# A change to a kernel

A Trainium2 kernel in Tile. Each change is traced through the code before it is run; then its result is given, and at the end why.

## The inputs

From the reference program:

~~~python
D_MODEL = 1024
BATCH = 1
SEQ = 256
DEPTH = 2
HGRN_HEADS = 8
HGRN_EXPAND = 128
HGRN_VDIM = 128
HGRN_KEY_WIDTH = HGRN_HEADS * HGRN_EXPAND
HGRN_VAL_WIDTH = HGRN_HEADS * HGRN_VDIM
HGRN_SCALE = HGRN_EXPAND ** -0.5
CHUNK = 64
F_MIN = 1e-6
CONV_CH = D_MODEL
CONV_K = 3
D_FF = 2816
N_EXPERTS = 8
TOP_K = 2
EPS = 1e-6
N_DENSE = (DEPTH + 1) // 2
N_MOE = DEPTH // 2
IN_SPLITS = (HGRN_KEY_WIDTH, HGRN_KEY_WIDTH, HGRN_VAL_WIDTH, HGRN_VAL_WIDTH,
             CONV_CH, CONV_CH, CONV_CH, D_MODEL, D_MODEL)
IN_WIDTH = sum(IN_SPLITS)
kernel_name = "hgrn2_shortconv_gated_merge_moe"
_drawn_inputs = setup_inputs
def setup_inputs(seed: int = 0) -> dict:
    key = jax.random.key(seed)
    ks = jax.random.split(key, 20)
    nrm = lambda k, shape, fan_in: jax.random.normal(k, shape, jnp.float32) * (fan_in ** -0.5)
    gain = lambda k, shape: 1.0 + 0.05 * jax.random.normal(k, shape, jnp.float32)
    return {
        "x": jax.random.normal(ks[0], (BATCH, SEQ, D_MODEL), jnp.float32),
        "w_in": nrm(ks[1], (DEPTH, D_MODEL, IN_WIDTH), D_MODEL),
        "lower_bounds": 0.1 * jax.random.normal(ks[2], (DEPTH, HGRN_KEY_WIDTH), jnp.float32),
        "hgrn_norm_w": gain(ks[3], (DEPTH, HGRN_VDIM)),
        "conv_w": nrm(ks[4], (DEPTH, CONV_K, CONV_CH), CONV_K),
        "w_proj_hgrn": nrm(ks[5], (DEPTH, HGRN_VAL_WIDTH, D_MODEL), HGRN_VAL_WIDTH),
        "w_proj_conv": nrm(ks[6], (DEPTH, CONV_CH, D_MODEL), CONV_CH),
        "w_out": nrm(ks[7], (DEPTH, D_MODEL, D_MODEL), D_MODEL),
        "norm_mix": gain(ks[8], (DEPTH, D_MODEL)),
        "norm_ffn": gain(ks[9], (DEPTH, D_MODEL)),
        "dense_w1": nrm(ks[10], (N_DENSE, D_MODEL, D_FF), D_MODEL),
        "dense_w3": nrm(ks[11], (N_DENSE, D_MODEL, D_FF), D_MODEL),
        "dense_w2": nrm(ks[12], (N_DENSE, D_FF, D_MODEL), D_FF),
        "router_w": nrm(ks[13], (N_MOE, D_MODEL, N_EXPERTS), D_MODEL),
        "expert_w1": nrm(ks[14], (N_MOE, N_EXPERTS, D_MODEL, D_FF), D_MODEL),
        "expert_w3": nrm(ks[15], (N_MOE, N_EXPERTS, D_MODEL, D_FF), D_MODEL),
        "expert_w2": nrm(ks[16], (N_MOE, N_EXPERTS, D_FF, D_MODEL), D_FF),
        "final_norm": gain(ks[17], (D_MODEL,)),
    }
def setup_inputs(seed=0):
    import zlib
    import numpy as np
    out = dict(_drawn_inputs(seed))
    spreads = {}
    factors = {'lower_bounds': 4.987}
    for name, (base, spread) in spreads.items():
        noise = np.random.default_rng([zlib.crc32(name.encode()), seed]).standard_normal(out[name].shape)
        drawn = base * np.exp(spread * noise) if base else spread * noise
        out[name] = __import__('jax').numpy.asarray(drawn.astype(out[name].dtype))
    for name, factor in factors.items():
        out[name] = (out[name] * factor).astype(out[name].dtype)
    return out
~~~

## The kernel

This version passes the check below. Parts that the changes do not touch are left out, as marked.

~~~python
from contextlib import ExitStack, nullcontext
import concourse.bass as bass
import concourse.tile as tile
from concourse import mybir
from concourse._compat import with_exitstack
from concourse.masks import make_identity
F32 = mybir.dt.float32
F32R = mybir.dt.float32r
I32 = mybir.dt.int32
AF = mybir.ActivationFunctionType
ALU = mybir.AluOpType
AX = mybir.AxisListType
D = 1024
KT = D // 128
S = 256
TT = S // 128
H = 8
NL = 2
FF = 2816
NE = 8
EPS = 1e-6
F_MIN = 1e-6
QSCALE = 128 ** -0.5
FCH = [(c, min(512, FF - c)) for c in range(0, FF, 512)]
@with_exitstack
def trunk_kernel(ctx: ExitStack, tc: tile.TileContext, x, w_in, lower_bounds, hgrn_norm_w, conv_w,
# ... lines 27 to 29 left out
    PS = bass.MemoryType.PSUM
    consts = ctx.enter_context(tc.tile_pool(name="consts", bufs=1))
    raws = ctx.enter_context(tc.tile_pool(name="raws", bufs=4))
    his = ctx.enter_context(tc.tile_pool(name="his", bufs=3))
    los = ctx.enter_context(tc.tile_pool(name="los", bufs=2))
    big = ctx.enter_context(tc.tile_pool(name="big", bufs=1))
    small = ctx.enter_context(tc.tile_pool(name="small", bufs=2))
    psum = ctx.enter_context(tc.tile_pool(name="psum", bufs=2, space=PS))
    def bc_row(ap1d, n):
        return bass.AP(tensor=ap1d.tensor, offset=ap1d.offset, ap=[[0, 128], [1, n]])
    def split(src, hi, lo):
        nc.scalar.activation(hi, src, AF.Copy)
        nc.vector.tensor_tensor(lo, src, hi.bitcast(F32), op=ALU.subtract)
    ring = {"raw": [None], "lo": [None], "once": [], "n": {"raw": 0, "lo": 0}, "fine": 0, "order": []}
    def from_ring(kind, pool, shape, dt):
        if kind == "raw" and ring["once"]:
            tag = ring["once"].pop(0)
        else:
            slots_ = ring[kind]
            tag = slots_[ring["n"][kind] % len(slots_)]
            ring["n"][kind] += 1
        if tag is None:
            return pool.tile(shape, dt, tag=kind, name="w" + kind)
        return big.tile(shape, dt, tag=tag, name="w" + kind)
    def wload(src2d, k0, nk, c0, ncol):
# ... lines 55 to 57 left out
        hi = his.tile([128, nk, ncol], F32R, tag="hi", name="whi")
# ... lines 59 to 70 left out
    def behind(ins):
        return nullcontext() if ins is None else tc.issue_after(ins.ins)
    def ORDER(a, d):
        return [(None, None), (None, None), (None, d), (a, d)]
    beside = []
    def tick():
        while beside:
            try:
                next(beside[0])
                return
            except StopIteration:
                beside.pop(0)
    def flush(left=0):
        while len(beside) > left:
            tick()
    def mm_cols(src2d, c0, ncol, hh, hl, after={}):
        nct = ncol // 128
        ps = psum.tile([128, nct, S], F32, tag="mm", name="psb")
# ... lines 89 to 109 left out
    def mm_toks(src2d, c0, hh, hl, after={}):
        ps = psum.tile([128, TT, 512], F32, tag="mm", name="psa")
        for half in range(2):
            wh, wl = wload(src2d, half * 4, 4, c0, 512)
            for k in range(4):
                kt = half * 4 + k
                for t in range(TT):
# ... lines 117 to 119 left out
                    nc.tensor.matmul(o, hh[:, kt, ts], wl[:, k, :], start=False, stop=False)
                    nc.tensor.matmul(o, hl[:, kt, ts], wh[:, k, :], start=False, stop=kt == KT - 1)
                for step in after.get(kt, ()):
                    step()
            tick()
        return ps
    xt = consts.tile([128, TT, D], F32, name="xt")
    xsrc = x[0].rearrange("(t p) d -> p t d", p=128)
    prow = consts.tile([104, 128], F32, name="prow")
    nc.sync.dma_start(xt[:, 0, :], xsrc[:, 0, :])
    nc.sync.dma_start(xt[:, 1, :], xsrc[:, 1, :])
    LB, CONV, MIX, FFN_, FIN = 0, 16, 64, 80, 96
    nc.sync.dma_start(prow[LB:CONV, :], lower_bounds.rearrange("l (h k) -> (l h) k", k=128))
    nc.sync.dma_start(prow[CONV:MIX, :], conv_w.rearrange("l j (c p) -> (l j c) p", p=128))
    nc.sync.dma_start(prow[MIX:FFN_, :], norm_mix.rearrange("l (c p) -> (l c) p", p=128))
    nc.sync.dma_start(prow[FFN_:FIN, :], norm_ffn.rearrange("l (c p) -> (l c) p", p=128))
    nc.sync.dma_start(prow[FIN:104, :], final_norm.rearrange("(c p) -> c p", p=128))
    ident = consts.tile([128, 128], F32, name="ident")
    make_identity(nc, ident)
    mhalf = consts.tile([128, 2 * H], F32, name="mhalf")
    nc.vector.memset(mhalf, -0.5)
    msq = consts.tile([128, 2, TT], F32, name="msq")
    rstd = consts.tile([128, TT], F32, name="rstd")
    def square(t, dh, junk):
        cs = slice(dh * 512, dh * 512 + 512)
        nc.scalar.activation(junk[:, t, cs], xt[:, t, cs], AF.Square, scale=1.0 / 32,
                             accum_out=msq[:, dh, t:t + 1])
    def make_rstd():
        nc.vector.scalar_tensor_tensor(rstd, msq[:, 0, :], EPS, msq[:, 1, :], op0=ALU.add, op1=ALU.add)
        nc.gpsimd.tensor_tensor(rstd, rstd, mhalf[:, 0:TT], op=ALU.pow)
    def big8(tag, shape, dt=F32):
        return big.tile(shape, dt, tag=tag, name=tag)
    junk0 = big8("tokA", [128, TT, D])
    for t in range(TT):
        for dh in range(2):
            square(t, dh, junk0)
    pcp = psum.tile([128, 512], F32, tag="o", name="pcp")
    nc.tensor.transpose(pcp[:, 0:104], prow, ident[0:104, 0:104])
    pcol = consts.tile([128, 104], F32, name="pcol")
    nc.vector.tensor_copy(pcol, pcp[:, 0:104])
    def to_cols(src, tags):
        hh, hl = (big8(tag, [128, KT, S], F32R) for tag in tags)
        for j in range(KT // 2):
            ps = transposed(src, j)
            split(ps, hh[:, 2 * j:2 * j + 2, :], hl[:, 2 * j:2 * j + 2, :])
        return hh, hl
    def transposed(src, j):
        ps = psum.tile([128, 2, S], F32, tag="so"[j % 2], name="pst")
        for i in range(2):
            kt = 2 * j + i
            for t in range(TT):
                nc.tensor.transpose(ps[:, i, t * 128:t * 128 + 128], src[:, t, kt * 128:kt * 128 + 128], ident)
        return ps
    def scaled_split(src, wcol, hi, lo):
        nc.scalar.activation(hi, src, AF.Copy, scale=wcol)
        return nc.vector.scalar_tensor_tensor(lo, src, wcol, hi.bitcast(F32), op0=ALU.mult, op1=ALU.subtract)
    cur = {}
    def cols(w, half):
        if half == 0:
            cur["x"] = [big8(tag, [128, KT, S], F32R) for tag in ("hlA", "hlB")]
        hh, hl = cur["x"]
        for j in range(half * 2, half * 2 + 2):
            ps = transposed(xt, j)
            for i in range(2):
                kt = 2 * j + i
                scaled_split(ps[:, i, :], pcol[:, w + kt:w + kt + 1], hh[:, kt, :], hl[:, kt, :])
    rbc = consts.tile([128, S], F32, name="rbc")
    def make_rbc():
        make_rstd()
        dg = big.tile([128, S], F32, tag="st00", name="dg")
        for t in range(TT):
            nc.vector.tensor_scalar(dg[:, t * 128:t * 128 + 128], ident, rstd[:, t:t + 1], None, op0=ALU.mult)
        ps = psum.tile([128, S], F32, tag="o", name="prb")
        nc.tensor.matmul(ps, ones, dg, start=True, stop=True)
        nc.vector.tensor_copy(rbc, ps)
    def by_rbc(out, src):
        n = src.shape[1]
        return nc.vector.tensor_tensor(out, src, rbc[:, None, :].to_broadcast([128, n, S]), op=ALU.mult)
    ones = consts.tile([128, 128], F32, name="ones")
    nc.gpsimd.memset(ones, 1.0)
    cols(MIX, 0)
    cols(MIX, 1)
    make_rbc()
    lb = consts.tile([128, NL, H], F32, name="lb")
    om = consts.tile([128, NL, H], F32, name="om")
    l0, l1 = pcol[:, 0:8], pcol[:, 8:16]
    sm = consts.tile([128, 6, H], F32, name="sm")
    mx, e0, e1, sinv, s0, s1 = (sm[:, i, :] for i in range(6))
    nc.vector.tensor_tensor(mx, l0, l1, op=ALU.max)
    nc.vector.tensor_tensor(e0, l0, mx, op=ALU.subtract)
    nc.vector.tensor_tensor(e1, l1, mx, op=ALU.subtract)
    nc.scalar.activation(sm[:, 1:3, :], sm[:, 1:3, :], AF.Exp)
    nc.vector.tensor_tensor(sinv, e0, e1, op=ALU.add)
    nc.vector.reciprocal(sinv, sinv)
    nc.vector.tensor_tensor(s0, e0, sinv, op=ALU.mult)
    nc.vector.tensor_tensor(s1, e1, sinv, op=ALU.mult)
    nc.vector.tensor_tensor(lb[:, 0, :], s0, s0, op=ALU.subtract)
    nc.vector.tensor_tensor(lb[:, 1, :], s0, s1, op=ALU.add)
    nc.vector.tensor_tensor(lb[:, 1, :], lb[:, 1, :], s0, op=ALU.subtract)
    nc.vector.tensor_scalar(om, lb, -1.0, 1.0, op0=ALU.mult, op1=ALU.add)
    lt = consts.tile([128, NE, NE], F32, name="lt")
    nc.gpsimd.memset(lt, 1.0)
    nc.gpsimd.affine_select(out=lt, in_=lt, pattern=[[1, NE], [-1, NE]], compare_op=ALU.is_ge,
                            fill=0.0, base=-1, channel_multiplier=0)
    up = consts.tile([128, 128], F32, name="up")
    nc.gpsimd.memset(up, 1.0)
    nc.gpsimd.affine_select(out=up, in_=up, pattern=[[1, 128]], compare_op=ALU.is_ge, fill=0.0,
                            base=-1, channel_multiplier=-1)
    iota = consts.tile([128, 128], F32, name="iota")
    nc.gpsimd.iota(iota, pattern=[[1, 128]], base=0, channel_multiplier=0,
                   allow_small_or_imprecise_dtypes=True)
    wbf = consts.tile([128, D], F32, name="wbf")
    nc.gpsimd.dma_start(wbf, bc_row(final_norm, D))
    bmask = consts.tile([128, 32, 4], F32, name="bmask")
    nc.gpsimd.memset(bmask, 1.0)
    nc.gpsimd.affine_select(out=bmask, in_=bmask, pattern=[[-4, 32], [0, 4]], compare_op=ALU.is_ge,
                            fill=0.0, base=0, channel_multiplier=1)
    nc.gpsimd.affine_select(out=bmask, in_=bmask, pattern=[[4, 32], [1, 4]], compare_op=ALU.is_ge,
                            fill=0.0, base=0, channel_multiplier=-1)
    levels = [4, 8, 16, 32, 64]
    masks = {}
    for m in levels[:3]:
        mk = consts.tile([128, 64 // m, m], F32, name=f"mask{m}")
        nc.gpsimd.memset(mk, 1.0)
        nc.gpsimd.affine_select(out=mk, in_=mk, pattern=[[-2 * m, 64 // m], [0, m]],
                                compare_op=ALU.is_ge, fill=0.0, base=0, channel_multiplier=1)
        nc.gpsimd.affine_select(out=mk, in_=mk, pattern=[[2 * m, 64 // m], [0, m]],
                                compare_op=ALU.is_ge, fill=0.0, base=m - 1, channel_multiplier=-1)
        masks[m] = mk
    def scores(fc, kk, qq, st):
        mul = lambda o, a, b: nc.vector.tensor_tensor(o, a, b, op=ALU.mult)
        rc = big8("bu", [128, 2, 1024])
        for g in range(2):
            fl, kf, qf = (a[g].rearrange("p h t -> p (h t)") for a in (fc, kk, qq))
# ... lines 254 to 266 left out
            for t in range(TT):
                ts = slice(t * 128, t * 128 + 128)
                ps = psum.tile([128, 4, 128], F32, tag="s", name="psd")
                for i in range(4):
                    nc.tensor.matmul(ps[:, i, :], kk[g][:, i, ts], qq[g][:, i, ts], start=i == 0, stop=True,
                                     skip_group_check=True)
                for i in range(4):
                    nc.vector.copy_predicated(st[g][t][:, i, :].rearrange("p (b r) -> p b r", r=4),
                                              bmask.bitcast(I32),
                                              ps[:, i, :].rearrange("p (b r) -> p b r", r=4))
            mul(k4, k4, f4[:, :, 3:4].to_broadcast([128, 256, 4]))
            mul(q4, q4, f4[:, :, 0:1].to_broadcast([128, 256, 4]))
            mul(f4[:, :, 0:1], f4[:, :, 0:1], f4[:, :, 3:4])
            yield
            for m in levels:
                nb = 64 // m
                for t in range(TT):
                    ps = psum.tile([128, 4, nb, m], F32, tag="s", name="psl")
                    qv = qq[g][:, :, t * 128:t * 128 + 128].rearrange("p h (b r) -> p h b r", r=2 * m)
                    sv = st[g][t].rearrange("p h (b r) -> p h b r", r=2 * m)
                    if m >= 32:
                        for b in range(nb):
                            rows = slice(2 * m * b, 2 * m * b + m)
                            for i in range(4):
                                nc.tensor.matmul(ps[rows, i, b, :], kk[g][:, i, t * 128 + 2 * m * b:t * 128 + 2 * m * b + m],
                                                 qv[:, i, b, m:2 * m], start=i == 0, stop=True,
                                                 skip_group_check=True)
                            nc.scalar.activation(sv[rows, :, b, m:2 * m], ps[rows, :, b, :], AF.Copy)
                        continue
                    for i in range(4):
                        nc.tensor.matmul(ps[:, i], kk[g][:, i, t * 128:t * 128 + 128],
                                         qv[:, i, :, m:2 * m], start=i == 0, stop=True,
                                         skip_group_check=True)
                    for i in range(4):
                        nc.vector.copy_predicated(sv[:, i, :, m:2 * m], masks[m].bitcast(I32), ps[:, i])
                n2 = 1024 // (2 * m)
                tv, kv, qv = (a.rearrange("p (b r) -> p b r", r=2 * m) for a in (fl, kf, qf))
                ta, tb = tv[:, :, 0:1], tv[:, :, m:m + 1]
                mul(kv[:, :, 0:m], kv[:, :, 0:m], tb.to_broadcast([128, n2, m]))
                mul(qv[:, :, m:2 * m], qv[:, :, m:2 * m], ta.to_broadcast([128, n2, m]))
                if m < 64:
                    mul(ta, ta, tb)
                yield
            ps = psum.tile([128, 4, 128], F32, tag="s", name="psx")
            for i in range(4):
                nc.tensor.matmul(ps[:, i, :], kk[g][:, i, 0:128], qq[g][:, i, 128:256], start=i == 0, stop=True,
                                 skip_group_check=True)
            nc.scalar.activation(st[g][2], ps, AF.Copy)
            yield
    def readout(st, v, gw, on):
        oss = small.tile([128, TT * H], F32, tag="oss", name="oss")
        orr = small.tile([128, TT * H], F32, tag="orr", name="orr")
        for t in range(TT):
            for g in range(2):
                ps = psum.tile([128, 4, 128], F32, tag="o", name="pso")
                for i in range(4):
                    hs = slice((g * 4 + i) * 128, (g * 4 + i) * 128 + 128)
                    if t == 0:
                        nc.tensor.matmul(ps[:, i, :], st[g][0][:, i, :], v[:, 0, hs], start=i == 0,
                                         stop=True, skip_group_check=True)
                    else:
                        nc.tensor.matmul(ps[:, i, :], st[g][2][:, i, :], v[:, 0, hs], start=i == 0,
                                         stop=False, skip_group_check=True)
                        nc.tensor.matmul(ps[:, i, :], st[g][1][:, i, :], v[:, 1, hs], start=False,
                                         stop=True, skip_group_check=True)
                c0 = t * H + g * 4
                for i in range(4):
                    hs = slice((g * 4 + i) * 128, (g * 4 + i) * 128 + 128)
                    nc.scalar.activation(on[:, t, hs], ps[:, i, :], AF.Square,
                                         accum_out=oss[:, c0 + i:c0 + i + 1])
                r = orr[:, c0:c0 + 4]
                nc.vector.tensor_scalar(r, oss[:, c0:c0 + 4], 1.0 / 128, EPS, op0=ALU.mult, op1=ALU.add)
                nc.gpsimd.tensor_tensor(r, r, mhalf[:, 0:4], op=ALU.pow)
                yield
                for i in range(4):
                    hs = slice((g * 4 + i) * 128, (g * 4 + i) * 128 + 128)
                    nc.vector.scalar_tensor_tensor(on[:, t, hs], ps[:, i, :], orr[:, c0 + i:c0 + i + 1],
                                                   gw[:, t, hs], op0=ALU.mult, op1=ALU.mult)
    moe_ps, last = {}, {}
    def route_start(l):
        rw = consts.tile([128, KT, NE], F32, name="rw")
# ... lines 348 to 356 left out
        moe_ps["pl"] = psum.tile([128, TT, NE], F32, tag="o", name="pl")
        for name in ("lg", "rank", "sel", "posm"):
            moe_ps[name] = consts.tile([128, TT, NE], F32, name=name)
        moe_ps["pp"] = psum.tile([128, 3, NE], F32, tag="o", name="pp")
    def route_cols(t, half):
        ks, ts = slice(half * 4, half * 4 + 4), slice(t * 128, t * 128 + 128)
        ps = psum.tile([128, 4, 128], F32, tag="s", name="pst")
        for i in range(4):
            kt = half * 4 + i
            nc.tensor.transpose(ps[:, i, :], xt[:, t, kt * 128:kt * 128 + 128], ident)
        return nc.scalar.activation(moe_ps["hc"][:, ks, ts], ps, AF.Copy)
    def route_logits(t, half):
        ts = slice(t * 128, t * 128 + 128)
        for kt in range(half * 4, half * 4 + 4):
            nc.tensor.matmul(moe_ps["pl"][:, t, :], moe_ps["hc"][:, kt, ts], moe_ps["rw"][:, kt, :],
                             start=kt == 0 and t == 0, stop=kt == KT - 1, skip_group_check=True)
    def route_rows(t, half):
        xw, hh, hl = (moe_ps[n] for n in ("xw", "hh", "hl"))
        cs = slice(half * 512, half * 512 + 512)
        nc.vector.tensor_tensor(xw[:, t, cs], xt[:, t, cs], moe_ps["wb"][:, cs], op=ALU.mult)
        split(xw[:, t, cs], hh[:, t, cs], hl[:, t, cs])
# ... lines 378 to 390 left out
    def route_slots(t):
        sel, posm, pp = (moe_ps[n][:, t] for n in ("sel", "posm", "pp"))
        nc.tensor.matmul(pp, up, sel, start=t == 0, stop=t == 1, skip_group_check=True)
        if t == 0:
            nc.tensor.matmul(moe_ps["pp"][:, 1], ones, sel, start=False, stop=False, skip_group_check=True)
        nc.vector.scalar_tensor_tensor(posm, pp, 1.0, sel, op0=ALU.add, op1=ALU.mult)
    def mixer(l):
# ... lines 398 to 425 left out
        st = [[big.tile([128, 4, 128], F32, tag=f"st{g}{p}", name="st") for p in range(3)]
# ... lines 427 to 437 left out
        hw = small.tile([128, 128], F32, tag="hw", name="hw", bufs=1)
# ... lines 439 to 453 left out
        on = big8("tokA", [128, TT, D])
        beside.append(readout(st, v, gw, on))
        bu = big8("bu", [128, KT, S])
# ... lines 457 to 498 left out
        for g in range(2):
            def done(t, src):
                cs = slice(g * 512, g * 512 + 512)
                nc.vector.tensor_tensor(xt[:, t, cs], xt[:, t, cs], src, op=ALU.add)
                if l % 2 == 1 and t == g == 1:
                    last["cols"] = route_cols(1, 1)
                with behind(last.get("cols")):
                    square(t, g, junk)
            if g == 0:
# ... lines 508 to 516 left out
            psg = [psum.tile([128, 512], F32, tag="mm", name="psa") for _ in range(TT)]
# ... lines 518 to 520 left out
            for t in range(TT):
                for kt in range(KT):
                    wh, wl = (a[:, kt % 4, :] for a in parts[kt // 4])
                    ts = slice(t * 128, t * 128 + 128)
                    o = psg[t]
                    nc.tensor.matmul(o, mh[:, kt, ts], wh, start=kt == 0, stop=False)
                    nc.tensor.matmul(o, mh[:, kt, ts], wl, start=False, stop=False)
                    nc.tensor.matmul(o, ml[:, kt, ts], wh, start=False, stop=kt == KT - 1)
                    for step, *args in PLAN.get(t * KT + kt, ()):
                        step(*args)
                done(t, psg[t])
        if l % 2 == 1:
            route_slots(0)
            route_logits(1, 1)
            last["sel"] = route_rank(1)
    PLAN = {5: [(route_cols, 0, 0)], 6: [(route_cols, 1, 0)], 8: [(route_logits, 0, 0), (route_rows, 0, 0)],
            9: [(route_logits, 1, 0), (route_rows, 1, 0)], 11: [(route_cols, 0, 1)],
            13: [(route_logits, 0, 1), (route_rank, 0), (route_rows, 0, 1)]}
    def dense(l):
# ... lines 540 to 542 left out
        j = l // 2
        pend = None
        ys = []
        def load(c0, n, d0, dn):
            return wload(dense_w2[j], c0 // 128, n // 128, d0, dn)
        def down(c0, n, ah, al, w, dh, cs):
            nt = n // 128
            for k in range(nt):
                for t in range(TT):
                    ts = slice(t * 128, t * 128 + 128)
                    o, wh, wl = ys[t * 2 + dh], w[0][:, k, cs], w[1][:, k, cs]
                    last = c0 + n == FF and k == nt - 1
                    nc.tensor.matmul(o, ah[:, k, ts], wh, start=c0 == 0 and k == 0, stop=False)
                    nc.tensor.matmul(o, ah[:, k, ts], wl, start=False, stop=False)
                    nc.tensor.matmul(o, al[:, k, ts], wh, start=False, stop=last)
        lo_, hi_ = slice(0, 512), slice(512, 1024)
        for ci, (c0, n) in enumerate(FCH):
            nt = n // 128
            pa = mm_cols(dense_w1[j], c0, n, hh, hl, enter if ci == 0 else {})
            sa = big8(("fc", "kk")[ci % 2], [128, nt, S])
            by_rbc(sa, pa)
            nc.scalar.activation(sa, sa, AF.Silu)
            pb = mm_cols(dense_w3[j], c0, n, hh, hl)
            nc.vector.tensor_tensor(sa, sa, pb, op=ALU.mult)
            ah = big8(("qq", "v")[ci % 2], [128, nt, S], F32R)
            al = big8(("bu", "sg7")[ci % 2], [128, nt, S], F32R)
            split(sa, ah, al)
            if ci == 0:
                ys = [psum.tile([128, 512], F32, tag="o" if i < 2 else "s", name="y") for i in range(4)]
            elif c0 + n < FF:
                for dh in range(2):
                    down(*pend, load(*pend[:2], dh * 512, 512), dh, lo_)
            else:
                junk = big8("tokA", [128, TT, D])
                def add(dh):
                    cs = (lo_, hi_)[dh]
                    for t in range(TT):
                        nc.vector.scalar_tensor_tensor(xt[:, t, cs], ys[t * 2 + dh], rstd[:, t:t + 1], xt[:, t, cs],
                                                       op0=ALU.mult, op1=ALU.add)
                    for t in range(TT):
                        square(t, dh, junk)
                w0 = load(*pend[:2], 0, 512)
                w = load(c0, n, 0, 1024)
                down(*pend, w0, 0, lo_)
                down(c0, n, ah, al, w, 0, lo_)
                add(0)
                ring["lo"] = ["tokB"]
                w1 = load(*pend[:2], 512, 512)
                ring["lo"] = [None]
                down(*pend, w1, 1, lo_)
                cols(MIX + 8 * (l + 1), 0)
                down(c0, n, ah, al, w, 1, hi_)
                add(1)
            pend = (c0, n, ah, al)
    def moe(l):
        j = l // 2
        ring["fine"] = 4
        make_rstd()
        ring["once"] = (["fc", "qq", "v", "sg8"] + [None] * 4 + ["hlC", "hlD", "tokA"]) * 2
        ring["raw"] = ["sg8"] + [None] * 4 + ["hlC", "hlD"]
        ring["lo"] = [None] * 2 + ["tokB"]
        ring["n"] = {"raw": 0, "lo": 0}
        hh, hl, lg, rank, sel, posm, pp = (moe_ps[n] for n in ("hh", "hl", "lg", "rank", "sel", "posm", "pp"))
        s1 = consts.tile([128, TT, NE], F32, name="sel1")
        s2 = consts.tile([128, TT, NE], F32, name="sel2")
        rs = consts.tile([128, NE], F32, name="rs")
        cnt = consts.tile([128, 1], F32, name="cnt")
        cnti = consts.tile([128, 1], I32, name="cnti")
        tmp = consts.tile([128, TT, NE], F32, name="rtmp")
        top = consts.tile([128, 2, TT], F32, name="top")
        mx2 = consts.tile([128, TT], F32, name="mx2")
        gates = consts.tile([128, TT, NE], F32, name="gates")
        def make_gates():
            nc.vector.tensor_tensor(lg, lg, rstd[:, :, None].to_broadcast([128, TT, NE]), op=ALU.mult)
            for i, s in enumerate((s1, s2)):
                nc.vector.tensor_tensor(tmp, lg, s, op=ALU.mult)
                nc.vector.tensor_reduce(top[:, i, :], tmp, axis=AX.X, op=ALU.add)
            nc.vector.tensor_tensor(mx2, top[:, 0, :], top[:, 1, :], op=ALU.max)
            for i in range(2):
                nc.vector.tensor_tensor(top[:, i, :], top[:, i, :], mx2, op=ALU.subtract)
            nc.scalar.activation(top, top, AF.Exp)
            nc.vector.tensor_tensor(mx2, top[:, 0, :], top[:, 1, :], op=ALU.add)
            nc.vector.reciprocal(mx2, mx2)
            for i in range(2):
                nc.vector.tensor_tensor(top[:, i, :], top[:, i, :], mx2, op=ALU.mult)
            for t in range(TT):
                nc.vector.tensor_scalar(gates[:, t, :], s1[:, t, :], top[:, 0, t:t + 1], None, op0=ALU.mult)
                nc.vector.scalar_tensor_tensor(gates[:, t, :], s2[:, t, :], top[:, 1, t:t + 1], gates[:, t, :],
                                               op0=ALU.mult, op1=ALU.add)
        def late():
            nc.vector.tensor_scalar(s1, rank, 0.0, None, op0=ALU.is_equal)
            nc.vector.tensor_scalar(s2, rank, 1.0, None, op0=ALU.is_equal)
            make_gates()
            for t in range(TT):
                nc.tensor.matmul(pp[:, 2, :], ones, sel[:, t, :], start=False, stop=t == 1, skip_group_check=True)
            nc.vector.tensor_reduce(cnt, pp[:, 2, :], axis=AX.X, op=ALU.max)
            nc.vector.tensor_copy(cnti, cnt)
        def slots(base):
            P2 = big8("sg7", [128, TT, NE, 128], F32R)
            P = [P2[:, t] for t in range(TT)]
            def hot(e2, ts=range(TT)):
                for t in ts:
                    for e in (2 * e2, 2 * e2 + 1):
                        d = nc.vector.tensor_scalar(P[t][:, e, :], iota, float(base + 1), posm[:, t, e:e + 1],
                                                    op0=ALU.add, op1=ALU.is_equal)
                return d
            def hot_t():
                PT = big8("v", [128, NE, S], F32R)
                for e2 in range(NE // 2):
                    ps = psum.tile([128, 2, S], F32, tag="s", name="ppt")
                    for i in range(2):
                        for t in range(TT):
                            nc.tensor.transpose(ps[:, i, t * 128:t * 128 + 128],
                                                P[t][:, 2 * e2 + i, :].bitcast(F32), ident)
                    nc.scalar.activation(PT[:, 2 * e2:2 * e2 + 2, :], ps, AF.Copy)
                return PT
            def gather(e2, first=False):
                xh = big8(("bu", "fc")[e2 % 2], [128, KT, 256], F32R)
                xl = big8(("kk", "qq")[e2 % 2], [128, KT, 256], F32R)
                def prod(pg, jj, part, t):
                    for i in range(2):
                        dsl = slice((2 * jj + i) * 128, (2 * jj + i) * 128 + 128)
                        nc.tensor.matmul(pg[:, i, :], part[:, t, dsl], P[t][:, 2 * e2:2 * e2 + 2, :],
                                         start=t == 0 and i == 0, stop=t == 1, skip_group_check=True)
                def take(pg, jj, part):
                    js = slice(2 * jj, 2 * jj + 2)
                    if part is hh:
                        nc.scalar.activation(xh[:, js, :], pg, AF.Copy)
                    else:
                        last["gather"] = nc.vector.tensor_copy(xl[:, js, :], pg)
                if first:
                    hot(e2, [0])
                    pgs = {}
                    for jj in range(KT // 2):
                        if jj < 2:
                            both = psum.tile([128, 2, 2, 256], F32, tag="mm", name="pg")
                        for pi, part in enumerate((hh, hl)):
                            if jj < 2:
                                pgs[jj, pi] = both[:, pi]
                            elif jj == 2:
                                pgs[jj, pi] = psum.tile([128, 2, 256], F32, tag="s", name="pg")
                            if jj < 3:
                                prod(pgs[jj, pi], jj, part, 0)
                    route_slots(1)
                    last["hot"] = hot(e2, [1])
                    with behind(last["sel"]):
                        route_rows(1, 1)
                    for jj in range(KT // 2):
                        for pi, part in enumerate((hh, hl)):
                            if jj == 3:
                                pgs[jj, pi] = psum.tile([128, 2, 256], F32, tag="os"[pi], name="pg")
                                prod(pgs[jj, pi], jj, part, 0)
                            prod(pgs[jj, pi], jj, part, 1)
                            take(pgs[jj, pi], jj, part)
                else:
                    for jj in range(KT // 2):
                        for part in (hh, hl):
                            pg = psum.tile([128, 2, 256], F32, tag="s", name="pg")
                            for t in range(TT):
                                prod(pg, jj, part, t)
                            take(pg, jj, part)
                pr = psum.tile([128, 2], F32, tag="s", name="pr")
                for i in range(2):
                    for t in range(TT):
                        nc.tensor.matmul(pr[:, i:i + 1], P[t][:, 2 * e2 + i, :].bitcast(F32), rstd[:, t:t + 1],
                                         start=t == 0 and i == 0, stop=t == 1, skip_group_check=True)
                nc.vector.tensor_copy(rs[:, 2 * e2:2 * e2 + 2], pr)
                return xh, xl
            def up_proj(src, c0, n, o, xh, xl, es):
                nh = (KT * n + 2047) // 2048
                per = KT // nh
                for half in range(nh):
                    wh, wl = wload(src, half * per, per, c0, n)
                    for k in range(per):
                        kt = half * per + k
                        nc.tensor.matmul(o, xh[:, kt, es], wh[:, k, :], start=kt == 0, stop=False)
                        nc.tensor.matmul(o, xh[:, kt, es], wl[:, k, :], start=False, stop=False)
                        nc.tensor.matmul(o, xl[:, kt, es], wh[:, k, :], start=False, stop=kt == KT - 1)
            def turn(e, c0, n, ci, sa, ys):
                nt = n // 128
                ps = psum.tile([128, nt, 128], F32, tag="s", name="pta")
                for k in range(nt):
                    nc.tensor.transpose(ps[:, k, :], sa[:, k * 128:k * 128 + 128], ident)
                ah = big.tile([128, nt, 128], F32R, tag=f"st{ci % 2}1", name="ahe")
                al = big.tile([128, nt, 128], F32R, tag=f"st{ci % 2}2", name="ale")
                split(ps, ah, al)
                return e, c0, n, ah, al, ys
            def down(e, c0, n, ah, al, ys, PT):
                nt = n // 128
                if e == NE - 1 and c0 + n == FF:
                    ring["fine"] = 3
                for d0, dn in ([(0, 512), (512, 512)] if n == 512 else [(0, 1024)]):
                    wh, wl = wload(expert_w2[j, e], c0 // 128, nt, d0, dn)
                    for dh in range(dn // 512):
                        for k in range(nt):
                            o = ys[d0 // 512 + dh]
                            ds_ = slice(dh * 512, dh * 512 + 512)
                            first = c0 == 0 and k == 0
                            end = c0 + n == FF and k == nt - 1
                            nc.tensor.matmul(o, ah[:, k, :], wh[:, k, ds_], start=first, stop=False)
                            nc.tensor.matmul(o, ah[:, k, :], wl[:, k, ds_], start=False, stop=False)
                            nc.tensor.matmul(o, al[:, k, :], wh[:, k, ds_], start=False, stop=end)
                if c0 + n == FF:
                    if e == NE - 1:
                        junk = big8("kk", [128, TT, D])
                    yhl = big8("tokA", [128, 2, D], F32R)
                    yh, yl = yhl[:, 0], yhl[:, 1]
                    for dh in range(2):
                        cs = slice(dh * 512, dh * 512 + 512)
                        split(ys[dh], yh[:, cs], yl[:, cs])
                        for t in range(TT):
                            ps = psum.tile([128, 512], F32, tag="s", name="psc")
                            pt = PT[:, e, t * 128:t * 128 + 128]
                            nc.tensor.matmul(ps, pt, yh[:, cs], start=True, stop=False)
                            nc.tensor.matmul(ps, pt, yl[:, cs], start=False, stop=True)
                            nc.vector.scalar_tensor_tensor(xt[:, t, cs], ps, gates[:, t, e:e + 1],
                                                           xt[:, t, cs], op0=ALU.mult, op1=ALU.add)
                            if e == NE - 1:
                                square(t, dh, junk)
            pend = None
            PT = None
            if base > 0:
                hot(0)
            nxt = gather(0, base == 0)
            if base == 0:
                c, d = last["cols"], last["hot"]
                ring["order"] = [(None, None), (None, None), (c, d), (c, d)]
            d_gather = last["gather"]
            for e in range(NE):
                if e % 2 == 0:
                    xh, xl = nxt
                es = slice((e % 2) * 128, (e % 2) * 128 + 128)
                ys = [psum.tile([128, 512], F32, tag="o", name="ye") for _ in range(2)]
                for ci, (c0, n) in enumerate(FCH):
                    ab = psum.tile([128, 2, 512], F32, tag="mm", name="ab")
                    up_proj(expert_w1[j, e], c0, n, ab[:, 0, 0:n], xh, xl, es)
                    if e == 0 and ci == 0:
                        with behind(d_gather):
                            for e2 in range(1, NE // 2):
                                hot(e2)
                            if base == 0:
                                late()
                    if e == 0 and ci == 3:
                        PT = hot_t()
                    if pend is not None:
                        pend = turn(*pend)
                    up_proj(expert_w3[j, e], c0, n, ab[:, 1, 0:n], xh, xl, es)
                    if e % 2 == 1 and e + 1 < NE and ci == 2:
                        nxt = gather(e // 2 + 1)
                    if pend is not None:
                        down(*pend, PT)
                    sa = big.tile([128, n], F32, tag=f"st{ci % 2}0", name="sae")
                    nc.scalar.activation(sa, ab[:, 0, 0:n], AF.Silu, scale=rs[:, e:e + 1])
                    nc.vector.scalar_tensor_tensor(sa, ab[:, 1, 0:n], rs[:, e:e + 1], sa, op0=ALU.mult, op1=ALU.mult)
                    pend = (e, c0, n, ci, sa, ys)
            down(*turn(*pend), PT)
        slots(0)
        n_max = nc.values_load(cnti[0:1, 0:1], min_val=0, max_val=S)
        with tc.If(n_max > 128):
            slots(128)
    for l in range(NL):
        mixer(l)
        if l % 2 == 0:
            dense(l)
        else:
            moe(l)
    fin = big8("tokA", [128, TT, D])
    make_rstd()
    osrc = out[0].rearrange("(t p) d -> p t d", p=128)
    for t in range(TT):
        for dh in range(2):
            cs = slice(dh * 512, dh * 512 + 512)
            nc.vector.scalar_tensor_tensor(fin[:, t, cs], xt[:, t, cs], rstd[:, t:t + 1], wbf[:, cs],
                                           op0=ALU.mult, op1=ALU.mult)
            nc.sync.dma_start(osrc[:, t, cs], fin[:, t, cs])
_INS = ['x', 'w_in', 'lower_bounds', 'hgrn_norm_w', 'conv_w', 'w_proj_hgrn', 'w_proj_conv', 'w_out',
        'norm_mix', 'norm_ffn', 'dense_w1', 'dense_w3', 'dense_w2', 'router_w', 'expert_w1',
        'expert_w3', 'expert_w2', 'final_norm']
_OUTS = [((1, 256, 1024), 'float32')]
def kernel(**inputs):
    import numpy as _np
    import concourse.bacc as _bacc
    import concourse.tile as _tile
    from concourse import mybir as _mybir
    from concourse.bass_utils import run_bass_kernel_spmd as _run
    nc = _bacc.Bacc("TRN2", target_bir_lowering=False, num_devices=1)
    arrays, args = {}, []
    for name in _INS:
        a = _np.ascontiguousarray(inputs[name])
        arrays[f"in_{name}_dram"] = a
        args.append(nc.dram_tensor(f"in_{name}_dram", a.shape, _mybir.dt.from_np(a.dtype), kind="ExternalInput").ap())
    for i, (shape, dtype) in enumerate(_OUTS):
        dt = _mybir.dt.from_np(_np.dtype(dtype))
        args.append(nc.dram_tensor(f"out_{i}_dram", shape, dt, kind="ExternalOutput").ap())
# ... lines 837 to 839 left out
    got = tuple(r.results[0][f"out_{i}_dram"] for i in range(len(_OUTS)))
    return got[0]
~~~

## The check

Each version is built for the chip and then run in the instruction-level simulator with its race detector on. The run must end, and the outputs must be finite and agree with the reference within bounds. A version can fail by a data race, a semaphore race, a deadlock, NaN or inf, wrong values, a read of memory that it has not written, or a refusal by the build. The simulator fills memory that was never written with NaN and refuses most reads of bytes that still belong to an earlier tile. Tile gives a tile its slot at its first write; tiles of one tag take their slots in the order in which the code first writes them, while other ready work may be reordered; a deadlock over slots is found when the kernel is built.

## Change 1, to the kernel above

~~~diff
--- before.py
+++ after.py
@@ -228,8 +228,6 @@
     iota = consts.tile([128, 128], F32, name="iota")
     nc.gpsimd.iota(iota, pattern=[[1, 128]], base=0, channel_multiplier=0,
                    allow_small_or_imprecise_dtypes=True)
-    wbf = consts.tile([128, D], F32, name="wbf")
-    nc.gpsimd.dma_start(wbf, bc_row(final_norm, D))
     bmask = consts.tile([128, 32, 4], F32, name="bmask")
     nc.gpsimd.memset(bmask, 1.0)
     nc.gpsimd.affine_select(out=bmask, in_=bmask, pattern=[[-4, 32], [0, 4]], compare_op=ALU.is_ge,
@@ -605,13 +603,15 @@
         hh, hl, lg, rank, sel, posm, pp = (moe_ps[n] for n in ("hh", "hl", "lg", "rank", "sel", "posm", "pp"))
         s1 = consts.tile([128, TT, NE], F32, name="sel1")
         s2 = consts.tile([128, TT, NE], F32, name="sel2")
-        rs = consts.tile([128, NE], F32, name="rs")
+        rg = consts.tile([128, TT, NE, 2], F32, name="rg")
+        sc = consts.tile([128, NE, 2], F32, name="sc")
+        nc.vector.tensor_copy(rg[:, :, :, 0], rstd[:, :, None].to_broadcast([128, TT, NE]))
         cnt = consts.tile([128, 1], F32, name="cnt")
         cnti = consts.tile([128, 1], I32, name="cnti")
         tmp = consts.tile([128, TT, NE], F32, name="rtmp")
         top = consts.tile([128, 2, TT], F32, name="top")
         mx2 = consts.tile([128, TT], F32, name="mx2")
-        gates = consts.tile([128, TT, NE], F32, name="gates")
+        gates = rg[:, :, :, 1]
         def make_gates():
             nc.vector.tensor_tensor(lg, lg, rstd[:, :, None].to_broadcast([128, TT, NE]), op=ALU.mult)
             for i, s in enumerate((s1, s2)):
@@ -655,6 +655,8 @@
                             nc.tensor.transpose(ps[:, i, t * 128:t * 128 + 128],
                                                 P[t][:, 2 * e2 + i, :].bitcast(F32), ident)
                     nc.scalar.activation(PT[:, 2 * e2:2 * e2 + 2, :], ps, AF.Copy)
+                if base == 0:
+                    by_slot(0, slice(1, 2))
                 return PT
             def gather(e2, first=False):
                 xh = big8(("bu", "fc")[e2 % 2], [128, KT, 256], F32R)
@@ -701,13 +703,16 @@
                             for t in range(TT):
                                 prod(pg, jj, part, t)
                             take(pg, jj, part)
-                pr = psum.tile([128, 2], F32, tag="s", name="pr")
+                by_slot(e2, slice(0, 1 if first else 2))
+                return xh, xl
+            def by_slot(e2, which):
+                pr = psum.tile([128, 2, 2], F32, tag="s", name="pr")
                 for i in range(2):
                     for t in range(TT):
-                        nc.tensor.matmul(pr[:, i:i + 1], P[t][:, 2 * e2 + i, :].bitcast(F32), rstd[:, t:t + 1],
-                                         start=t == 0 and i == 0, stop=t == 1, skip_group_check=True)
-                nc.vector.tensor_copy(rs[:, 2 * e2:2 * e2 + 2], pr)
-                return xh, xl
+                        nc.tensor.matmul(pr[:, i, which], P[t][:, 2 * e2 + i, :].bitcast(F32),
+                                         rg[:, t, 2 * e2 + i, which], start=t == 0 and i == 0, stop=t == 1,
+                                         skip_group_check=True)
+                nc.vector.tensor_copy(sc[:, 2 * e2:2 * e2 + 2, which], pr[:, :, which])
             def up_proj(src, c0, n, o, xh, xl, es):
                 nh = (KT * n + 2047) // 2048
                 per = KT // nh
@@ -745,20 +750,28 @@
                 if c0 + n == FF:
                     if e == NE - 1:
                         junk = big8("kk", [128, TT, D])
-                    yhl = big8("tokA", [128, 2, D], F32R)
-                    yh, yl = yhl[:, 0], yhl[:, 1]
+                    if e % 2 == 0:
+                        last["y"] = big8("tokA", [128, 2, D], F32R)
+                        for dh in range(2):
+                            gated(ys[dh], e, last["y"][:, :, dh * 512:dh * 512 + 512])
+                        return
                     for dh in range(2):
                         cs = slice(dh * 512, dh * 512 + 512)
-                        split(ys[dh], yh[:, cs], yl[:, cs])
+                        odd = small.tile([128, 2, 512], F32R, tag="y", name="y", bufs=1)
+                        gated(ys[dh], e, odd)
                         for t in range(TT):
                             ps = psum.tile([128, 512], F32, tag="s", name="psc")
-                            pt = PT[:, e, t * 128:t * 128 + 128]
-                            nc.tensor.matmul(ps, pt, yh[:, cs], start=True, stop=False)
-                            nc.tensor.matmul(ps, pt, yl[:, cs], start=False, stop=True)
-                            nc.vector.scalar_tensor_tensor(xt[:, t, cs], ps, gates[:, t, e:e + 1],
-                                                           xt[:, t, cs], op0=ALU.mult, op1=ALU.add)
+                            for i, y in enumerate((last["y"][:, :, cs], odd)):
+                                for q in range(2):
+                                    nc.tensor.matmul(ps, PT[:, e - 1 + i, t * 128:t * 128 + 128], y[:, q],
+                                                     start=i == q == 0, stop=i == q == 1)
+                            nc.vector.tensor_tensor(xt[:, t, cs], xt[:, t, cs], ps, op=ALU.add)
                             if e == NE - 1:
                                 square(t, dh, junk)
+            def gated(src, e, y):
+                g = sc[:, e, 1:2]
+                nc.scalar.activation(y[:, 0], src, AF.Copy, scale=g)
+                nc.vector.scalar_tensor_tensor(y[:, 1], src, g, y[:, 0].bitcast(F32), op0=ALU.mult, op1=ALU.subtract)
             pend = None
             PT = None
             if base > 0:
@@ -792,11 +805,13 @@
                     if pend is not None:
                         down(*pend, PT)
                     sa = big.tile([128, n], F32, tag=f"st{ci % 2}0", name="sae")
-                    nc.scalar.activation(sa, ab[:, 0, 0:n], AF.Silu, scale=rs[:, e:e + 1])
-                    nc.vector.scalar_tensor_tensor(sa, ab[:, 1, 0:n], rs[:, e:e + 1], sa, op0=ALU.mult, op1=ALU.mult)
+                    nc.scalar.activation(sa, ab[:, 0, 0:n], AF.Silu, scale=sc[:, e, 0:1])
+                    nc.vector.scalar_tensor_tensor(sa, ab[:, 1, 0:n], sc[:, e, 0:1], sa, op0=ALU.mult, op1=ALU.mult)
                     pend = (e, c0, n, ci, sa, ys)
             down(*turn(*pend), PT)
         slots(0)
+        last["wbf"] = big8("bu", [128, D])
+        nc.gpsimd.dma_start(last["wbf"], bc_row(final_norm, D))
         n_max = nc.values_load(cnti[0:1, 0:1], min_val=0, max_val=S)
         with tc.If(n_max > 128):
             slots(128)
@@ -808,6 +823,7 @@
             moe(l)
     fin = big8("tokA", [128, TT, D])
     make_rstd()
+    wbf = last["wbf"]
     osrc = out[0].rearrange("(t p) d -> p t d", p=128)
     for t in range(TT):
         for dh in range(2):
~~~

### Trace

1. The hunks, in order.
- Hunk 1 removes `wbf` from `consts` (4096 B per partition) and its GpSimd DMA.
- Hunk 2 replaces `rs` by `rg` [128,2,8,2] and `sc` [128,8,2], fills `rg[:, :, :, 0]` from `rstd`, and makes `gates` the view `rg[:, :, :, 1]`.
- Hunk 3 adds `by_slot(0, slice(1, 2))` to `hot_t` when `base == 0`.
- Hunk 4 moves the `pr` matmuls into `by_slot`; `pr` becomes [128,2,2], PSUM tag "s".
- Hunk 5 keeps an even expert's gated output in tag "tokA", adds `odd` in `small` (tag "y", bufs=1), and scatters two experts per PSUM group.
- Hunk 6 reads the scale from `sc[:, e, 0:1]` and allocates `wbf` on tag "bu" of `big`, between `slots(0)` and `tc.If`.
- Hunk 7 reads `wbf` from `last["wbf"]` after the layers.

2. `rg`. `make_rstd()` precedes the copy in `moe`, so column 0 is written before the first `by_slot`. `gates[:, t, :]` has 8 elements at step 2, fp32 in SBUF, used by VectorE `tensor_scalar` and `scalar_tensor_tensor`; both inputs start at partition 0. Column 1 is written in `late()`, at e=0, ci=0 of `slots(0)`.

3. Is column 1 of `rg` read before `late()`? `gather(0, True)` calls `by_slot(0, slice(0, 1))`, column 0 only. `hot_t` at e=0, ci=3 reads column 1 for experts 0 and 1, after `late()`. `gather(1)`, `gather(2)`, `gather(3)` run at e=1, 3, 5, ci=2, with `slice(0, 2)`. In `slots(128)`, `gather(0, False)` reads both columns, long written. Every read follows its write.

4. Is `sc` written before use? `sc[:, 0, 0:1]` is first read at e=0, ci=0, after `gather(0)`. `sc[:, 0, 1:2]` is first read in `gated` for e=0. FCH has 6 chunks, the last (2560, 256), and its `down` runs at e=1, ci=0, after `hot_t`. `sc[:, 2:4, :]` is written at e=1, ci=2 and first read at e=2, ci=0. `sc[:, 6:8, :]` is written at e=5 and read from e=6. Each write touches only its own pair of experts, so the gate of e=1, read at e=2, ci=0, is intact.

5. The flags in `by_slot`. With `slice(0, 2)`: (i=0,t=0) has `start=True` and writes columns 0–1; (0,1) adds; (1,0) writes columns 2–3 without start; (1,1) adds. The Trainium skill, "PSUM — Partial Sum Buffer", states that the first flag clears the written-bits of the whole bank and that a later matmul overwrites where the bit is clear. So (1,0) overwrites. With `slice(1, 2)` only columns 1 and 3 are written, and `pr[:, :, which]` copies only those. `pr` is written and copied within the call, so tag "s" (2 slots) turns over.

6. The arithmetic. `P` is one-hot from token to slot, so `sc[slot, e, 1]` is the gate of the token in that slot, and 0 for an empty slot. Scaling rows by slot before the scatter equals scaling by token after it. In the scatter, `start=i == q == 0` holds only on the first of four matmuls and `stop=i == q == 1` only on the last. `PT[:, e - 1 + i]` pairs expert e−1 with `last["y"]` and e with `odd`. `y[:, 0]` is written as F32R by ScalarE from PSUM with a [128,1] fp32 scale; `y[:, 1]` comes from VectorE with one PSUM input. Both read the same bank of `ys[dh]`, and the second reads the first's output, which orders them.

7. Tag "tokA" and tag "y". `last["y"]` for e=0 is written at e=1, ci=0, last read at e=2, ci=0, and the next is written at e=3, ci=0. `ring["once"]` holds "tokA" at positions 11 and 22. The e=0 chunks issue 4 loads at ci=0 and 6 at each of ci=1..3, which is 22 if each `wload` draws one raw tile; those lines are left out. On that count "tokA" is free again before e=1. `odd` for dh=1 waits on the dh=0 matmuls, which are issued earlier. `down` for e=7 allocates `junk` on "kk" after the last reader of `xl`. For even e, `gated` releases `ys` before the early `return` matters.

8. Space. `wbf` leaves `consts` (−4096 B) and `odd` enters `small` (2 × 512 × 4 = +4096 B). `rg` and `sc` take 128 + 64 B against 32 + 64 B removed. The net growth is about 100 B. The removed DMA takes with it only the final multiply's wait, which the new DMA supplies.

9. The new home of `wbf`. `big` has `bufs=1`, so tag "bu" has one slot. In `slots(0)`, "bu" holds `xh` for e2=0 and e2=2. The e2=2 tile is last read by `up_proj` at e=5. The DMA `nc.gpsimd.dma_start(last["wbf"], ...)` then takes the slot. Its size, 4096 B, fits the 8192 B slot, and a source with step 0 only repeats a read. Its readers are the four `scalar_tensor_tensor(fin[:, t, cs], ..., wbf[:, cs], ...)` at the end, so it holds the slot across `tc.If`.

10. Does anything inside `tc.If` need "bu"? `slots(128)` calls `gather(0, base == 0)`, whose first line is `xh = big8(("bu", "fc")[e2 % 2], [128, KT, 256], F32R)`. For e2=0 this is "bu". The block is traced at build time whatever `n_max` becomes. Code order of first writes on "bu" is `wbf`, then this `xh`, then the `xh` of e2=2. The first write of `xh` is the `activation` in `take`, and it needs the slot released by `wbf`.

11. Can `wbf` be released first? Its release depends on all four final multiplies. These read `xt`, which the block updates by `tensor_tensor(xt[:, t, cs], xt[:, t, cs], ps, ...)`, and `rstd`, remade from the `msq` that `square` writes at e=7 in the block. Those updates depend on `up_proj`, which reads `xh`. The chain is: `xh` waits for the release of `wbf`, the release waits for the final multiplies, the multiplies wait for `xt`, and `xt` waits for `xh`. No reordering breaks it, since each link is a data or slot dependence. This is a cycle over the one slot.

12. Weighing. Steps 2 to 8 show no unwritten read, wrong flag or illegal operand in the printed lines. The cycle of step 11 holds on every schedule and does not depend on the routing data, because the conditional body is built in any case. A space refusal from the small growth is possible but not shown, and ranks below. A deadlock over slots is found at build time, so the forecast is that the build stops on the "bu" slot held by `wbf` and wanted by `xh` in `slots(128)`.

Verdict before the run: it deadlocks (chance of passing: 6 in 100).

### Result

The version deadlocked.

~~~text
DeadlockException: Deadlock detected!
Tile bu_13789 (needed by I-13783, BassTileConditionalBlock from kernel.py::816) is waiting for a slot of tag 'bu' (without tag= or offset=, a tile's tag is its name) of pool 'big' (bufs=1); all of that tag's slots are held by bu_13767.
If the tiles on a line above must be live at the same time, raise bufs= for their tag or give some of them another tag.
  line 853, in kernel: with _tile.TileContext(nc) as tc:
~~~

## Trying a fix

Steps 9 to 11 found this: `bu_13767` is `wbf`, and `bu_13789` is the `xh` of `slots(128)`, wanted by the conditional block I-13783 while pool `big` has `bufs=1`. The repair writes `wbf` after that block; `bu` has no later printed tile.

~~~diff
--- before.py
+++ after.py
@@ -811,9 +811,9 @@
             down(*turn(*pend), PT)
         slots(0)
-        last["wbf"] = big8("bu", [128, D])
-        nc.gpsimd.dma_start(last["wbf"], bc_row(final_norm, D))
         n_max = nc.values_load(cnti[0:1, 0:1], min_val=0, max_val=S)
         with tc.If(n_max > 128):
             slots(128)
+        last["wbf"] = big8("bu", [128, D])
+        nc.gpsimd.dma_start(last["wbf"], bc_row(final_norm, D))
     for l in range(NL):
         mixer(l)
~~~

The slot of `bu` now passes from the last `xh` in `slots(128)` to `wbf`, so the block waits for nothing behind it, and the final multiplies wait for the DMA as before. The patch adds no bytes. What remains is a fault hidden behind the deadlock: the growth of about 100 B, or the longer hold of `tokA` inside the block, where the ring's printed list no longer draws that tag. Both look unlikely. Chance of passing: 87 in 100.

The patched version passed the check.

The pass confirms that no slot cycle is left, that the version fits in memory, and that its values hold in the simulator; it was not run on a chip. Whether the conditional body was executed is not shown. The patch cures the fault: it keeps `wbf` on "bu" and out of `consts`. It gives up the chance to load `wbf` beside the conditional block, since the DMA now follows it.

## Why change 1 failed

The deciding rule is in the message: tiles that must be live together need as many slots of their tag, or different tags. The patch needs neither, because `wbf` does not have to be live during the block. A conditional block counts as one unit, so it waits for any slot that its body wants. In the unchanged kernel `wbf` had its own place in `consts`, and the last "bu" tile before the block was last read at e=5.

On a chip. The build stops while the instructions are being ordered, so no program exists and nothing reaches a chip.

The trace in hindsight. Steps 9 to 11 decided it. The message names the conditional block as the waiter, earlier than the `activation` in `take` of step 10; the cycle is the same. Step 7's count of 22 raw draws rested on left-out `wload` lines and said so. The space doubt of step 12 is settled: the patched version adds no bytes to the change and was built. Its pass tests the hunks of the change together, none of them alone, and what they do inside `slots(128)` only if that body was executed.

To carry over. When a long-lived tile is moved onto a borrowed tag of a `bufs=1` pool, list every allocation of that tag between its first write and its last read, including those inside a `tc.If` body. If that tag has one slot and any reader of the tile depends on one of them, or, for a tile first written outside the `tc.If` body, on anything in a `tc.If` body that holds one, the build deadlocks.
